# A change to a kernel

A Trainium2 kernel in Tile. Each change is traced through the code before it is run; then its result is given, and at the end why.

## The inputs

From the reference program:

~~~python
D_MODEL = 1024
BATCH = 1
SEQ = 128
DEPTH = 1
DEC_BATCH = 1
DEC_SEQ = 1024
PAST_LEN = 128
GRID_W = 64
HEAD_SIZE = 64
D_RWKV = D_MODEL // 2
N_HEADS_RWKV = D_RWKV // HEAD_SIZE
D_CONV = D_MODEL // 2
CONV_WIDTH = 3
LORA_DECAY = 64
LORA_ICLR = 64
D_FF = 2816
N_DIR = 2
N_MOD = 9
N_NORMS = 6
EPS_RMS = 1e-6
EPS_GN = 64e-5
HALF_STEP = 0.5
D_IN = 4 * D_RWKV + 3 * D_CONV + 2 * D_MODEL
kernel_name = "bidir_rwkv7_shortconv_macaron_prefix_dit_step"
_first_inputs = setup_inputs
_narrow_inputs = setup_inputs
~~~

The reference program's inputs, by name, type and shape:

~~~text
x_prompt: float32 [1, 128, 1024]
x_sample: float32 [1, 1024, 1024]
c: float32 [1, 1024]
state_rwkv: float32 [1, 1, 2, 8, 64, 64]
c_ctx: float32 [1024]
w_mod: float32 [1, 1024, 9216]
b_mod: float32 [1, 9216]
norm_g: float32 [1, 6, 1024]
ffn1_w13: float32 [1, 1024, 5632]
ffn1_w2: float32 [1, 2816, 1024]
ffn2_w13: float32 [1, 1024, 5632]
ffn2_w2: float32 [1, 2816, 1024]
w_in: float32 [1, 1024, 5632]
mu_shift: float32 [1, 2, 2, 1024]
decay_w0: float32 [1, 2, 512]
decay_w1: float32 [1, 2, 1024, 64]
decay_w2: float32 [1, 2, 64, 512]
iclr_a0: float32 [1, 2, 512]
iclr_a1: float32 [1, 2, 1024, 64]
iclr_a2: float32 [1, 2, 64, 512]
k_k: float32 [1, 512]
k_a: float32 [1, 512]
r_k: float32 [1, 8, 64]
gn_gain: float32 [1, 512]
gn_bias: float32 [1, 512]
conv_w: float32 [1, 3, 512]
conv_b: float32 [1, 512]
w_branch_a: float32 [1, 512, 1024]
w_branch_b: float32 [1, 512, 1024]
w_out: float32 [1, 1024, 1024]
~~~

## The kernel

This version passes the check below. Parts that the changes do not touch are left out, as marked.

~~~python
from contextlib import ExitStack
import numpy as np
import concourse.bass as bass
import concourse.tile as tile
from concourse import mybir
from concourse._compat import with_exitstack
F32 = mybir.dt.float32
F32R = mybir.dt.float32r
I32 = mybir.dt.int32
AF = mybir.ActivationFunctionType
ALU = mybir.AluOpType
AX = mybir.AxisListType
PSUM = bass.MemoryType.PSUM
DRAM = bass.MemoryType.DRAM
D = 1024
NCTX = 128
NLAT = 1024
T = NCTX + NLAT
FF = 2816
CDEC = float(np.exp(-0.5))
NT = 3
TW = T // NT
# ... lines 23 to 49 left out
def body(ctx: ExitStack, tc: tile.TileContext, I: dict, y_prompt, y_sample, new_state):
    nc = tc.nc
    V, G, S, PE, SP = nc.vector, nc.gpsimd, nc.scalar, nc.tensor, nc.sync
    def pool(stack, name, bufs=1, space=None):
        kw = {} if space is None else {"space": space}
        return stack.enter_context(tc.tile_pool(name=name, bufs=bufs, **kw))
    per = pool(ctx, "per")
    dram = pool(ctx, "dram", 1, DRAM)
    hp = pool(ctx, "hp")
    wp = {"st": pool(ctx, "wst", 3), "hi": pool(ctx, "whi", 4), "lo": pool(ctx, "wlo", 4)}
    tp = pool(ctx, "tmp", 4)
    tiny = pool(ctx, "tiny", 2)
    psp = pool(ctx, "psum", 2, PSUM)
    rr = [0]
    def pd(name="pd"):
        rr[0] += 1
        tag = ("mm", "sq", "yy", "mm", "sq", "oc")[rr[0] % 6]
        return psp.tile([128, TW], F32, name=name, tag=tag, bufs=1 if tag in ("yy", "oc") else 2)
    def tmp(name, dt=F32, tag="t"):
        return tp.tile([128, TW], dt, name=name, tag=tag)
    cst = per.tile([128, C_N], F32, name="cst")
    SP.dma_start(cst, I["cst"])
# ... lines 72 to 79 left out
    mod = per.tile([128, 72, 2], F32, name="mod")
    sc = per.tile([128, 8, 2], F32, name="sc")
    prm = {}
    def pcol(base, n):
        return par[:, base:base + n]
    NG = pcol(0, 48)
    BM = pcol(48, 72)
    o2 = 128
    W0, A0 = pcol(o2, 8), pcol(o2 + 8, 8)
    KK_, KA_, RK_, GG_, GB_ = (pcol(o2 + 16 + 4 * i, 4) for i in range(5))
# ... lines 90 to 96 stand in the diff
    gd = [dram.tile([128, T], F32, name=f"gd{p}") for p in range(4)]
    gad = [dram.tile([128, T], F32, name=f"gad{m}") for m in range(8)]
    gbd = [dram.tile([128, T], F32, name=f"gbd{m}") for m in range(8)]
    yad = [dram.tile([128, T], F32, name=f"yad{p}") for p in range(4)]
    cbvd = [dram.tile([128, T], F32, name=f"cbvd{j}") for j in range(4)]
    hh, hl = {}, {}
    def h_alloc(k, t):
        hh[k, t] = hp.tile([128, TW], F32R, name=f"hh{k}_{t}", tag=f"hh{k}_{t}")
        hl[k, t] = hp.tile([128, TW], F32R, name=f"hl{k}_{t}", tag=f"hl{k}_{t}")
    def split(hi, lo, src, eng=V):
        S.activation(out=hi, in_=src, func=AF.Copy)
        eng.tensor_tensor(out=lo, in0=src, in1=hi.bitcast(F32), op=ALU.subtract)
    def load_w(src, nk, eng=V):
        out = []
        with tc.high_priority(offset=LEAD):
            for k0 in range(0, nk, 4):
# ... lines 113 to 116 left out
                SP.dma_start(st[:, :n], src[k0 * 128:(k0 + n) * 128].rearrange("(k p) m -> p k m", p=128))
# ... lines 118 to 120 left out
    def dense(ps, w, nk, xs):
        for k in range(nk):
            (hi, lo), (xh, xl) = w[k], xs[k]
            PE.matmul(ps, lo, xh, start=(k == 0), stop=False)
            PE.matmul(ps, hi, xl, start=False, stop=False)
            PE.matmul(ps, hi, xh, start=False, stop=(k == nk - 1))
# ... lines 127 to 130 left out
        tt = tiny.tile([128, 16], F32, name="nt", tag="nt")[:, :n]
        y = tiny.tile([128, 16], F32, name="ny", tag="ny")[:, :n]
        V.tensor_scalar(out=h, in0=x, scalar1=-0.5, scalar2=None, op0=ALU.mult)
        V.tensor_scalar(out=y.bitcast(I32), in0=x.bitcast(I32), scalar1=1, scalar2=None, op0=ALU.arith_shift_right)
        V.tensor_scalar(out=y.bitcast(I32), in0=y.bitcast(I32), scalar1=-1, scalar2=0x5F3759DF, op0=ALU.mult, op1=ALU.add)
# ... lines 136 to 142 left out
        V.tensor_scalar(out=x, in0=ps[:, :n], scalar1=scale, scalar2=eps, op0=ALU.mult, op1=ALU.add)
        return newton(x, n)
    def compact(sq, n, rhs, nr, scale, eps, tag="sc"):
        ps = psp.tile([128, 16], F32, name="cps", tag=tag, bufs=1 if tag == "oc" else 2)
# ... lines 147 to 150 left out
        ps = psp.tile([128, TW], F32, name="bcps", tag="sc")
# ... lines 152 to 154 left out
        S.activation(out=bc, in_=ps, func=AF.Copy)
# ... lines 156 to 195 left out
    def mod_direct(mp, hc):
        ps = psp.tile([128, 512], F32, name="mps", tag="sq")
# ... lines 198 to 202 left out
        row = mp.tile([2, 512], F32, name="mrow", tag="mst", bufs=3)
        S.activation(out=row, in_=ps[0:2], func=AF.Copy)
        ps = psp.tile([128, 4, 2], F32, name="mpt", tag="sq")
# ... lines 206 to 209 left out
        V.tensor_tensor(out=mod[:, j0:j0 + n], in0=ps, in1=BM[:, j0:j0 + n].unsqueeze(2).to_broadcast([128, n, 2]), op=ALU.add)
# ... lines 211 to 231 left out
    def mod_pre(name, n, jscale):
        t_ = per.tile([128, 8, 2], F32, name="g_" + name)
        V.scalar_tensor_tensor(out=t_, in0=chunk_(jscale), scalar=1.0, in1=ng(n), op0=ALU.add, op1=ALU.mult)
        return t_
    def mod_post(name, n, jgate, f):
        t_ = per.tile([128, 8, 2], F32, name="p_" + name)
        V.scalar_tensor_tensor(out=t_, in0=chunk_(jgate), scalar=f, in1=ng(n), op0=ALU.mult, op1=ALU.mult)
        return t_
    GROUPS = [3] * 6 + [4]
    def ffn(ap_, op_, sp, w13, w2, lead, between, done, each=None):
        O = [[op_.tile([128, TW], F32, name=f"o{m}_{t}", tag=f"o{m}_{t}") for t in range(NT)] for m in range(8)]
        ss = [sp.tile([128, TW], F32, name=f"ss{t}", tag=f"ss{t}") for t in range(NT)]
        f0 = 0
        for gi, gn in enumerate(GROUPS):
            first, last = gi == 0, gi == len(GROUPS) - 1
            A = {}
# ... lines 248 to 288 left out
    with ExitStack() as ph:
        op_ = pool(ph, "outp", 1)
        sp = pool(ph, "sp", 1)
        with ExitStack() as p0:
            xr_p = pool(p0, "xr", 2)
            mdp = pool(p0, "md", 4)
            X = [[op_.tile([128, TW], F32, name=f"x{k}_{t}", tag=f"o{k}_{t}") for t in range(NT)] for k in range(8)]
# ... lines 296 to 371 left out
    with ExitStack() as ph:
# ... lines 373 to 377 left out
        def rows_of(name, tag, src, k, eng):
# ... lines 379 to 381 left out
            dst = hp.tile([128, 3, 128], F32, name=name, tag=f"{tag}{k}_0")
# ... lines 383 to 396 left out
        def done(t, O, ss):
            if t == 2:
                rs = compact(ss, 3, ones, 1, 1.0 / D, 1e-6)
                for k in (5, 0, 6, 1, 2, 7, 3, 4):
# ... lines 401 to 407 left out
                    SP.dma_start(y_sample[0, 640:1024, k * 128:(k + 1) * 128].rearrange("(i p) m -> p i m", p=128), ot[k])
                return
            if t == 0:
                for k in range(8):
                    x = tmp("xf")
                    SP.dma_start(x, xd[k][2])
                    xt.append(rows_of("xt", "hh", x, k, S))
            postnorm(t, O, ss, env["p5"], False, False, xpool, sp)
            for i in range(3):
                tt = 3 * t + i
                orow = sp.tile([128, D], F32, name="orow", tag="orow", bufs=2)
                for hf in range(2):
                    ps = psp.tile([128, 4, 128], F32, name="pto", tag="sc")
                    for k in range(4):
                        PE.transpose(ps[:, k], O[hf * 4 + k][t][:, i * 128:(i + 1) * 128], ident)
                    S.activation(out=orow[:, hf * 512:(hf + 1) * 512], in_=ps.rearrange("p a b -> p (a b)"), func=AF.Copy)
                SP.dma_start(y_prompt[0] if tt == 0 else y_sample[0, (tt - 1) * 128:tt * 128], orow)
        ffn(ap_, op_, sp, I["ffn2_w13"][0], I["ffn2_w2"][0], [(0, 1), (2,)], between, done, each)
def mixer(nc, tc, pool, env):
# ... lines 427 to 430 left out
    V, G, S, PE, SP, I = e.V, e.G, e.S, e.PE, e.SP, e.I
    split, load_w, dense, hx, newton, compact = e.split, e.load_w, e.dense, e.hx, e.newton, e.compact
    ident, bones, masks, smask, sel, ones, per = e.ident, e.bones, e.masks, e.smask, e.sel, e.ones, e.per
    unit = e.unit
    ops2 = e.ops2
    opd, vd, bvd, gd, gad, gbd, yad, cbvd, xd = e.opd, e.vd, e.bvd, e.gd, e.gad, e.gbd, e.yad, e.cbvd, e.xd
    hh, hl = e.hh, e.hl
    dram = e.dram
    def small(name, n):
        return per.tile([128, n], F32, name=name)
# ... lines 441 to 450 stand in the diff
        V.memset(fb2[x], -0.5)
        kr = slice(64 - 64 * x, 128 - 64 * x)
        V.tensor_copy(fa2[x][kr], c1[kr])
        V.tensor_copy(fb2[x][kr], c0[kr])
    rk4, gg4, gb4 = small("rk4", 4), small("gg4", 4), small("gb4", 4)
    for dst, src in ((rk4, e.RK_), (gg4, e.GG_), (gb4, e.GB_)):
        V.tensor_scalar(out=dst, in0=src, scalar1=0.25, scalar2=None, op0=ALU.mult)
    cw2, cb2 = small("cw2", 12), small("cb2", 4)
    V.tensor_scalar(out=cw2, in0=e.CW_, scalar1=0.5, scalar2=None, op0=ALU.mult)
    V.tensor_scalar(out=cb2, in0=e.CB_, scalar1=0.5, scalar2=None, op0=ALU.mult)
    w_in = I["w_in"][0]
    NI = 18
    nd = [dram.tile([2, 16, 1024], F32, name=f"nd{i}") for i in range(NI)]
    xdd = [dram.tile([2, 16, 1024], F32, name=f"xdd{i}") for i in range(NI)]
    with ExitStack() as ph:
        st = pool(ph, "scan_static")
        sc = pool(ph, "scan", 1)
        s2 = pool(ph, "scan2", 2)
        q2 = pool(ph, "q2", 2)
        q1 = pool(ph, "q1", 1)
        ps_, tmp = e.psp, e.tmp
        SG = st.tile([128, 4, 65], F32, name="sg")
        YS = st.tile([128, 256], F32, name="ys")
        YL = st.tile([128, 4, 2, 256], F32, name="yl")
        ZV = [st.tile([128, 4, 2, 128], F32, name=f"zv{i}") for i in range(4)]
        UB = [st.tile([128, 2, 128], F32, name=f"ub{i}") for i in range(2)]
        G.memset(SG[:, :, 0:1], 0.0)
        for t_ in UB + [YS]:
            G.memset(t_, 0.0)
        HR = [slice(0, 64), slice(64, 128)]
        def proj(col, evac, ts=range(NT)):
            w = load_w(w_in[:, col:col + 128], 8, G)
            for t in ts:
# ... lines 484 to 505 stand in the diff
            proj(1536 + p * 128, to_dram(gd[p], AF.Tanh, scale=0.5))
        def job_gate(m):
            proj(3584 + m * 128, to_dram(gad[m], AF.Tanh, scale=0.5))
            proj(3584 + 1024 + m * 128, to_dram(gbd[m], AF.Tanh, scale=0.5))
        def job_conv(j):
            u_ = {}
            def ev_cc(t, ps):
                u_[t] = tmp("ccs")
                S.activation(out=u_[t], in_=ps, func=AF.Copy)
            def ev_xc(t, ps):
                u = u_[t]
                V.tensor_tensor(out=u, in0=u, in1=ps, op=ALU.mult)
                c = tmp("cnv")
                S.activation(out=c, in_=u, func=AF.Identity, scale=cw2[:, 4 + j:5 + j], bias=cb2[:, j:j + 1])
                segs = [(0, 1, 128), (128, 4, 64)] if t == 0 else [(0, 6, 64)]
                for o, n, w_ in segs:
                    uu = u[:, o:o + n * w_].rearrange("p (n w) -> p n w", w=w_)
                    cc = c[:, o:o + n * w_].rearrange("p (n w) -> p n w", w=w_)
                    V.scalar_tensor_tensor(out=cc[:, :, 1:], in0=uu[:, :, :w_ - 1], scalar=cw2[:, j:j + 1], in1=cc[:, :, 1:], op0=ALU.mult, op1=ALU.add)
                    V.scalar_tensor_tensor(out=cc[:, :, :w_ - 1], in0=uu[:, :, 1:], scalar=cw2[:, 8 + j:9 + j], in1=cc[:, :, :w_ - 1], op0=ALU.mult, op1=ALU.add)
                u_[t] = c
            def ev_cb(t, ps):
                o = tmp("fso", tag="s")
                V.tensor_tensor(out=o, in0=u_[t], in1=ps, op=ALU.mult)
                SP.dma_start(cbvd[j][:, t * TW:(t + 1) * TW], o)
            proj(2048 + 512 + j * 128, ev_cc)
            proj(2048 + 1024 + j * 128, ev_xc)
            proj(2048 + j * 128, ev_cb)
        def job_lora(d):
            w = s2.tile([128, 8, 128], F32, name="lw", tag="AB0")
            SP.dma_start(w[:, :, 0:64], I["decay_w1"][0, d].rearrange("(k p) m -> p k m", p=128))
            SP.dma_start(w[:, :, 64:128], I["iclr_a1"][0, d].rearrange("(k p) m -> p k m", p=128))
            wb32 = s2.tile([128, 8, 128], F32, name="lwb", tag="AB0")
            for i in range(2):
                mu = e.MU_[:, (d * 2 + i) * 8:(d * 2 + i + 1) * 8].unsqueeze(2).to_broadcast([128, 8, 64])
# ... lines 541 to 543 left out
            def parts(src, p0, t0, p1, t1):
                hi, lo = (p0.tile([128, 8, 128], F32R, name="lph", tag=t0), p1.tile([128, 8, 128], F32R, name="lpl", tag=t1))
# ... lines 546 to 550 left out
            G.memset(w2s, 0.0)
            SP.dma_start(w2s[0:64, 0:4], I["decay_w2"][0, d].rearrange("r (k m) -> r k m", m=128))
            SP.dma_start(w2s[64:128, 4:8], I["iclr_a2"][0, d].rearrange("r (k m) -> r k m", m=128))
            w2 = parts(w2s, sc, "un", sc, "lm")
            zs = YL.rearrange("p b i t -> p (b i t)")
            for t in range(NT):
                ps = ps_.tile([128, TW], F32, name="lz", tag="sc")
                dense(ps, wb, 8, hx(t))
                S.activation(out=zs[:, t * TW:(t + 1) * TW], in_=ps, func=AF.Copy)
            for t in range(NT):
                ps = ps_.tile([128, TW], F32, name="lz", tag="sc")
                dense(ps, wa, 8, hx(t))
                z = tmp("lzs")
                S.activation(out=z, in_=ps, func=AF.Copy)
                for o0, s0, n in shifted(t, d):
                    V.tensor_tensor(out=z[:, o0:o0 + n], in0=z[:, o0:o0 + n], in1=zs[:, s0:s0 + n], op=ALU.add)
                S.activation(out=z[0:64], in_=z[0:64], func=AF.Tanh)
# ... lines 568 to 578 stand in the diff
                a, b = max(t * TW, s0), min((t + 1) * TW, s1)
                if a >= b:
                    continue
                if d == 0:
                    a = max(a, s0 + 1)
                else:
                    b = min(b, s1 - 1)
                out.append((a - t * TW, a - 1 if d == 0 else a + 1, b - a))
# ... lines 587 to 619 stand in the diff
        def stage_v(p, t0, n, zv):
            nb = n // 64
            v = oload(vd[p], t0, n, "lv")
            ps = ps_.tile([128, 4, 64], F32, name="vt", tag="oc", bufs=1)
            for i in range(nb):
                for h in range(2):
                    hr, kr = HR[h], HR[1 - h]
                    PE.matmul(ps[kr, i], v[hr, i * 64:i * 64 + 64], ident[hr, hr], start=True, stop=True)
            for h in range(2):
                S.activation(out=zv[HR[1 - h], 0:nb, p % 2, HR[h]], in_=ps[HR[1 - h], 0:nb], func=AF.Copy)
        def oload(src, t0, n, tag):
            a = q1.tile([128, 256], F32, name=tag, tag=tag)[:, :n]
            SP.dma_start(a, src[:, t0:t0 + n])
            return a
        def zi(g, b):
# ... lines 635 to 643 stand in the diff
            L = q1.tile([128, 4, 65], F32, name="fl", tag="fl")[:, :nb]
            fl = "p s t -> p (s t)"
            V.tensor_tensor_scan(out=L.rearrange(fl), data0=smask[:, :nb * 65], data1=sg.rearrange(fl), initial=0.0, op0=ALU.mult, op1=ALU.add)
            Fd = q1.tile([128, 4, 65], F32, name="ff", tag="ff")[:, :nb]
            S.activation(out=Fd, in_=L, func=AF.Exp, scale=-CDEC)
            Gd = L
            S.activation(out=Gd, in_=L, func=AF.Exp, scale=CDEC)
            if d == 0:
                fa, fr, fb = Fd[:, :, 0:64], Fd[:, :, 1:65], Gd[:, :, 1:65]
            else:
                fa, fr, fb = Gd[:, :, 1:65], Gd[:, :, 0:64], Fd[:, :, 0:64]
# ... lines 655 to 665 stand in the diff
                V.tensor_tensor(out=E[hr, s0:s0 + nb, h, 0:64], in0=kw[hr, h].rearrange(c3, t=64), in1=fa[hr], op=ALU.mult)
                V.tensor_tensor(out=E[hr, s0:s0 + nb, h, 64:128], in0=r[hr].rearrange(c3, t=64), in1=fr[hr], op=ALU.mult)
            mk = masks[d].unsqueeze(1).to_broadcast([128, nb, 128])
            for h in range(2):
                ps = ps_.tile([128, 4, 128], F32, name="scr", tag="sc")
                hr, kr = slice(64 * h, 64 * h + 64), slice(64 - 64 * h, 128 - 64 * h)
                for i in range(nb):
                    PE.matmul(ps[:, i], BK[hr, i].rearrange("p x t -> p (x t)"), E[hr, s0 + i, h], start=True, stop=True)
                V.tensor_tensor(out=TT[hr, s0:s0 + nb], in0=ps[hr, :nb], in1=mk[hr], op=ALU.mult)
                S.activation(out=E[kr, s0:s0 + nb, h], in_=ps[kr, :nb], func=AF.Copy)
                G.tensor_tensor(out=E[kr, s0:s0 + nb, h], in0=E[kr, s0:s0 + nb, h], in1=mk[kr], op=ALU.mult)
            N = q1.tile([128, 4, 32], F32, name="nt_", tag="nt_")[:, :nb]
            for h in range(2):
                for b_ in range(2):
                    S.activation(out=N[quad(h, b_)], in_=TT[quad(h, b_), s0:s0 + nb, 32 * b_:32 * b_ + 32], func=AF.Copy)
            SP.dma_start(diag(nd[it], d, s0, nb), N)
            ps = ps_.tile([128, 4, 128], F32, name="bkt", tag="sc")
            for i in range(nb):
                PE.transpose(ps[:, i], BK[:, i].rearrange("p x t -> p (x t)"), ident)
            S.activation(out=BT[:, s0:s0 + nb], in_=ps[:, :nb], func=AF.Copy)
        def quad(h, b):
            return slice(64 * h + 32 * b, 64 * h + 32 * b + 32)
        def ap_(t_, off, dims):
            return bass.AP(tensor=t_.tensor, offset=t_.offset + off, ap=[list(t_.ap[0])] + [list(x) for x in dims])
        def diag(t_, d, s0, nb):
            return bass.AP(tensor=t_.tensor, offset=t_.offset + (d * 16 + s0 * 4) * 1024, ap=[[32, 128], [4096, nb], [1, 32]])
        def lanes(t_, r, n):
            ps = t_.ap[0][0]
            return bass.AP(tensor=t_.tensor, offset=t_.offset + r * ps, ap=[[4 * ps, 32], [1, n]])
        def solve(A, it):
            un = sc.tile([128, 1152], F32, name="un", tag="un")
            SP.dma_start(un[:, 0:1024], bass.AP(tensor=nd[it].tensor, offset=nd[it].offset, ap=[[1024, 32], [0, 4], [1, 1024]]))
            Lm = sc.tile([128, 1024], F32, name="lm", tag="lm")
            V.tensor_copy(Lm[0:64].rearrange("p (i j) -> p j i", j=32), un[0:64, 0:1024].rearrange("p (a b) -> p a b", b=32))
            S.activation(out=Lm[64:128], in_=un[64:128, 0:1024], func=AF.Copy)
# ... lines 701 to 707 stand in the diff
                V.tensor_tensor(out=pv, in0=a, in1=b, op=ALU.mult)
                V.tensor_reduce(out=out, in_=pv, axis=AX.X, op=ALU.add)
            for m in range(1, 8):
                dot(ap_(X8, m, [(80, 4), (8, 10)]), ap_(Lm, 32 * m, [(264, 4), (0, 10), (1, m + 1)]), ap_(X8, 0, [(80, 4), (8, 10), (1, m + 1)]), (4, 10, m + 1))
            V.tensor_copy(ap_(YS, 0, [(72, 4), (32, 2), (1, 8)]), ap_(X8, 64, [(80, 4), (8, 2), (1, 8)]))
            for B in range(1, 4):
                n, w = 2 * B, 8 * B
                dot(ap_(RR, 0, [(8, n), (1, 8)]), ap_(Lm, 32 * w, [(0, n), (32, 8), (1, w)]), ap_(YS, 0, [(32, n), (0, 8), (1, w)]), (n, 8, w))
                dot(ap_(YS, w, [(32, n), (1, 8)]), ap_(X8, 80 * B, [(0, n), (1, 8), (8, 8)]), ap_(RR, 0, [(8, n), (0, 8), (1, 8)]), (n, 8, 8))
            for r in range(4):
                SP.dma_start(xdd[it].rearrange("d u (b r x) -> (d u) b r x", b=4, r=4)[:, :, r],
                                         lanes(YS, r, 256).rearrange("p (b x) -> p b x", b=4))
# ... lines 720 to 726 stand in the diff
            for h in range(2):
                for b_ in range(2):
                    S.activation(out=blk(T0, h, b_, b_), in_=D0[quad(h, b_)], func=AF.Copy)
            ps = ps_.tile([128, 2, 4, 32], F32, name="trx", tag="sq")
            for s in range(4):
# ... lines 732 to 744 stand in the diff
            ps = ps_.tile([128, 4, 32], F32, name="l64", tag="sq")
            order = [(d, h, d, 1 - d) for d in range(2) for h in range(2)]
            for s in range(4):
                for d, h, b0, b1 in order:
                    PE.matmul(ps[quad(h, b1), s], blk(A["T"][d], h, b0, b1)[:, s], TB[d][quad(h, b0), s], start=True, stop=True)
            S.activation(out=PB, in_=ps, func=AF.Copy)
            ps2 = ps_.tile([128, 4, 32], F32, name="l64b", tag="sq")
            for s in range(4):
                for d, h, b0, b1 in order:
                    PE.matmul(ps2[quad(h, b0), s], PB[quad(h, b1), s], D0[quad(h, b1), s] if d == 0 else blk(T1, h, b1, b1)[:, s], start=True, stop=True)
            for d, h, b0, b1 in order:
                if h:
                    V.tensor_copy(blk(A["T"][d], h, b0, b1), ps2[quad(h, b0)])
                else:
                    S.activation(out=blk(A["T"][d], h, b0, b1), in_=ps2[quad(h, b0)], func=AF.Copy)
        def group(products):
            head = None
            for f in products:
# ... lines 763 to 765 left out
                else:
                    tc.add_manual_dep(ins.ins, head.ins.name, mybir.DependencyInfo(mybir.DependencyClass.NoSync, mybir.DependencyReason.DATA), reason="in a row")
        def cells(w, s):
            return [w[HR[h], s, :, HR[h]] for h in range(2)]
        def spare(d):
            return [UB[d][HR[h], :, HR[h]] for h in range(2)]
        def move(src, dst):
            S.activation(out=dst[0], in_=src[0], func=AF.Copy)
            V.tensor_copy(dst[1], src[1])
        def step(A, chains, first):
            sq = ps_.tile([128, 2, 4, 64], F32, name="sq", tag="sq")
# ... lines 777 to 781 left out
            for c, w, s, Ff, ydst, dst in chains:
                for h in range(2):
                    if dst and Ff is None:
                        S.activation(out=dst[h], in_=cells(w, s)[h], func=AF.Copy)
                    elif dst:
                        for pp in range(2):
                            S.activation(out=dst[h][:, pp], in_=cells(w, s)[h][:, pp], func=AF.Copy, scale=Ff(pp)[HR[h]])
            rz = q1.tile([128, 4, 64], F32, name="rz", tag="rz")
            S.activation(out=rz, in_=sq[:, 0], func=AF.Copy)
            for i in range(4):
                for h in range(2):
                    PE.matmul(yp[HR[h], i], W[i][h], E[i][:, h, 64:128], start=(i == 0), stop=False)
            for i in range(4):
                for h in range(2):
                    PE.matmul(sq[HR[h], 1, i], TT[i][HR[h], 0:64], rz[HR[h], i], start=True, stop=True)
            for d, (c, w, s, Ff, ydst, dst) in enumerate(chains):
                z = cells(w, s)
                S.activation(out=z[1], in_=sq[HR[1], 1, 2 * d:2 * d + 2], func=AF.Copy)
                V.tensor_copy(z[0], sq[HR[0], 1, 2 * d:2 * d + 2])
            bt = [lambda i=i, h=h: PE.matmul(sq[HR[h], 0, i], BT[i][:, HR[h]], W[i][h], start=True, stop=True) for i, h in last if chains[i // 2][-1]]
            yz = [lambda i=i, h=h: PE.matmul(yp[HR[h], i], W[i][h][HR[h]], TT[i][HR[h], 64:128], start=False, stop=(i == 3)) for i in range(4) for h in range(2)]
            group(bt + yz)
            for d, (c, w, s, Ff, ydst, dst) in enumerate(chains):
                for h in range(2):
                    if dst and Ff is None:
                        V.tensor_tensor(out=dst[h], in0=sq[HR[h], 0, 2 * d:2 * d + 2], in1=dst[h], op=ALU.add)
                    elif dst:
                        for pp in range(2):
                            V.scalar_tensor_tensor(out=dst[h][:, pp], in0=sq[HR[h], 0, 2 * d + pp], scalar=Ff(pp)[HR[h]], in1=dst[h][:, pp], op0=ALU.mult, op1=ALU.add)
            for d, (c, w, s, Ff, ydst, dst) in enumerate(chains):
                if first:
                    S.activation(out=ydst, in_=yp[:, 2 * d:2 * d + 2], func=AF.Copy)
                else:
                    V.tensor_tensor(out=ydst, in0=ydst, in1=yp[:, 2 * d:2 * d + 2], op=ALU.add)
        def item_bufs():
            ab = [s2.tile([128, 2, 4, 128], F32, name=f"ab{d}", tag=f"AB{d}") for d in range(2)]
            return {"T": [t_[:, 0] for t_ in ab], "BT": [t_[:, 1] for t_ in ab],
                    "FT": [s2.tile([128, 4], F32, name=f"ft{d}", tag=f"FT{d}") for d in range(2)],
# ... lines 820 to 846 stand in the diff
                for h in range(2):
                    PE.matmul(ps[HR[h]], stt[:, d], ident[:, HR[h]], start=True, stop=True)
                u = cells(ZV[zi(p // 2, 3 * d)], 3 * d)
                for h in range(2):
                    if d == 0:
                        V.tensor_copy(u[h][:, p % 2], ps[HR[h]])
                    else:
                        V.tensor_scalar(out=u[h][:, p % 2], in0=ps[HR[h]], scalar1=A["FT"][1][HR[h], 2 * (p % 2) + 1:2 * (p % 2) + 2], scalar2=None, op0=ALU.mult)
        def decay(A, d, c):
            return lambda pp: A["FT"][d][:, 2 * pp + c:2 * pp + c + 1]
        def seq_latent(g, j, A, nxt):
            if j == 0:
                for pp in range(2):
                    init_state(2 * g + pp, A)
            for t in range(2 * j, 2 * j + 2):
                chains = []
                for d in range(2):
                    c, cn = ((t, t + 1), (15 - t, 14 - t))[d]
                    z = zi(g, c // 4)
                    if t == 8:
                        move(spare(d), cells(ZV[z], c % 4))
                    if d == 0:
                        Ff = decay(A, 0, c % 2)
                    elif c % 2:
                        Ff = decay(A, 1, 0)
                    else:
                        Ff = decay(nxt, 1, 1) if nxt else None
                    dst = None if t == 15 else spare(d) if t == 7 else cells(ZV[zi(g, cn // 4)], cn % 4)
# ... lines 875 to 881 stand in the diff
                    c = (t, 1 - t)[d]
                    u = cells(ZV[z], c)
                    if t:
                        move(spare(d), u)
                    else:
                        for x in u:
                            V.memset(x, 0.0)
                    Ff = decay(A, 0, c) if d == 0 else decay(A, 1, 0) if c else None
                    chains.append((c, ZV[z], c, Ff, YL[:, z, :, c * 64:c * 64 + 64], spare(d)))
                step(A, chains, t == 0)
            for pp in range(2):
# ... lines 893 to 899 stand in the diff
        job_rkv(0, ((0, 1), (2,)))
        with tc.high_priority(offset=20000):
# ... lines 902 to 908 stand in the diff
        late = (5, 6, 7)
        A = {}
        def front(i):
            g, j = items[i]
            A[i] = item_bufs()
            if g < 2:
                stage_b(g, 0, NCTX + j * 128, A[i], i)
                stage_b(g, 1, NCTX + (7 - j) * 128, A[i], i)
            else:
                for d in range(2):
                    stage_b(j, d, 0, A[i], i)
        def ks(g, *bs):
            return [(stage_k, 2 * g + pp, NCTX + b * 256, 256) for b in bs for pp in range(2)]
        def vs(g, *bs):
            return [(stage_v, 2 * g + pp, NCTX + b * 256, 256, ZV[zi(g, b)]) for b in bs for pp in range(2)]
        def fs(g, *bs):
            return [(finish, 2 * g + pp, NCTX + b * 256, 256, YL[:, zi(g, b), pp]) for b in bs for pp in range(2)]
# ... lines 926 to 938 stand in the diff
        def chain():
            return tc.high_priority(offset=40000)
        def beside():
            return tc.high_priority(offset=39300)
        with beside():
            side(before[-1])
        with chain():
            front(0)
            solve(A[0], 0)
        for i, (g, j) in enumerate(items):
            with chain():
# ... lines 950 to 956 stand in the diff
                    solve(A[i + 1], i + 1)
            with tc.high_priority(offset=39900):
                side(before.get(i, ()))
            with beside():
                side(after_.get(i, ()))
            for f, a in fill.get(i, ()):
                f(a)
    with ExitStack() as ph:
        sp = pool(ph, "sp", 1)
        bp = pool(ph, "brp", 1)
        pd, tmp = e.pd, e.tmp
        br = {}
        for nm, src in (("a", yad), ("b", cbvd)):
            for k in range(4):
                for t in range(NT):
                    x = tmp("brl")
                    SP.dma_start(x, src[k][:, t * TW:(t + 1) * TW])
                    hi = bp.tile([128, TW], F32R, name=f"br{nm}{k}{t}h", tag=f"o{k if nm == 'a' else 4 + k}_{t}")
                    lo = bp.tile([128, TW], F32R, name=f"br{nm}{k}{t}l", tag=f"l{nm}{k}_{t}")
# ... lines 976 to 980 left out
        for m in range(8):
            wa = load_w(I["w_branch_a"][0, :, m * 128:(m + 1) * 128], 4)
            wb = load_w(I["w_branch_b"][0, :, m * 128:(m + 1) * 128], 4)
            for t in range(NT):
                pa = pd("pa")
                dense(pa, wa, 4, [br["a", k, t] for k in range(4)])
                pb = pd("pb")
                dense(pb, wb, 4, [br["b", k, t] for k in range(4)])
                ta = tmp("ta", tag="s")
                SP.dma_start(ta, gad[m][:, t * TW:(t + 1) * TW])
                tb = tmp("tb", tag="s")
# ... lines 992 to 997 left out
        ss = [sp.tile([128, TW], F32, name=f"ss{t}", tag=f"ss{t}") for t in range(NT)]
# ... lines 999 to 1034 left out
~~~

## The check

Each version is built for the chip and then run in the instruction-level simulator with its race detector on. The run must end, and the outputs must be finite and agree with the reference within bounds. A version can fail by a data race, a semaphore race, a deadlock, NaN or inf, wrong values, a read of memory that it has not written, or a refusal by the build. The simulator fills memory that was never written with NaN and refuses most reads of bytes that still belong to an earlier tile. Tile gives a tile its slot at its first write; tiles of one tag take their slots in the order in which the code first writes them, while other ready work may be reordered; a deadlock over slots is found when the kernel is built.

## Change 1, to the kernel above

~~~diff
--- before.py
+++ after.py
@@ -90,7 +90,7 @@
     CW_, CB_ = pcol(o2 + 36, 12), pcol(o2 + 48, 4)
     MU_ = pcol(o2 + 52, 32)
     xd = [[dram.tile([128, TW], F32, name=f"xd{k}_{t}") for t in range(NT)] for k in range(8)]
-    ops2 = [dram.tile([128, 7, 2, T], F32, name=f"opd{g}") for g in range(2)]
+    ops2 = [dram.tile([128, 9, 2, T], F32, name=f"opd{g}") for g in range(2)]
     opd = [ops2[p // 2][:, :, p % 2] for p in range(4)]
     vd = [dram.tile([128, T], F32, name=f"vd{p}") for p in range(4)]
     bvd = [dram.tile([128, T], F32, name=f"bvd{p}") for p in range(4)]
@@ -441,10 +441,9 @@
     hw0, ha0 = small("hw0", 8), small("ha0", 8)
     V.tensor_scalar(out=hw0, in0=e.W0, scalar1=0.5, scalar2=None, op0=ALU.mult)
     V.tensor_scalar(out=ha0, in0=e.A0, scalar1=0.5, scalar2=None, op0=ALU.mult)
-    c1, c0, c02 = small("c1", 4), small("c0", 4), small("c02", 4)
+    c1, c0 = small("c1", 4), small("c0", 4)
     V.tensor_scalar(out=c1, in0=e.KA_, scalar1=0.5, scalar2=None, op0=ALU.mult)
     V.tensor_scalar(out=c0, in0=e.KA_, scalar1=-0.5, scalar2=1.0, op0=ALU.mult, op1=ALU.add)
-    V.tensor_scalar(out=c02, in0=c0, scalar1=2.0, scalar2=None, op0=ALU.mult)
     fa2, fb2 = ([small(f"{n}{x}", 4) for x in range(2)] for n in ("fa", "fb"))
     for x in range(2):
         V.memset(fa2[x], -0.5)
@@ -484,22 +483,25 @@
                 ps = ps_.tile([128, TW], F32, name="pj", tag="mm")
                 dense(ps, w, 8, hx(t))
                 evac(t, ps)
-        def to_dram(dst, func=AF.Copy, mk=None, **kw):
+        def to_dram(dst, func=AF.Copy, **kw):
             def f(t, ps):
-                o = mk() if mk else tmp("fso", tag="s")
+                o = tmp("fso", tag="s")
                 S.activation(out=o, in_=ps, func=func, **kw)
                 SP.dma_start(dst[:, t * TW:(t + 1) * TW], o)
             return f
+        def mirrored(p, row, sign, t0, n):
+            t_ = ops2[p // 2]
+            ps = 18 * T
+            return bass.AP(tensor=t_.tensor, offset=t_.offset + 2 * row * T + p % 2 * T + t0, ap=[[64 * ps + 2 * sign * T, 2], [ps, 64], [1, n]])
         def k_to_dram(p):
             def f(t, ps):
                 o = tmp("fso", tag="s")
                 S.activation(out=o, in_=ps, func=AF.Copy)
-                for h in range(2):
-                    SP.dma_start(opd[p][HR[h], 4 - h, t * TW:(t + 1) * TW], o[HR[h]])
+                SP.dma_start(mirrored(p, 5, -1, t * TW, TW), o)
             return f
         def job_rkv(p, parts=(range(NT),)):
             for ts in parts:
-                proj(p * 128, to_dram(opd[p][:, 2]), ts)
+                proj(p * 128, to_dram(opd[p][:, 3]), ts)
                 proj(512 + p * 128, k_to_dram(p), ts)
                 proj(1024 + p * 128, to_dram(vd[p]), ts)
         def job_g(p):
@@ -568,11 +570,28 @@
                 zh = tmp("lzh", F32R)
                 zl = tmp("lzl", F32R)
                 split(zh, zl, z)
-                for i in range(2):
-                    for p in range(4):
-                        ps2 = ps_.tile([128, TW], F32, name="lo2", tag="sq")
-                        dense(ps2, [w2[i * 4 + p]], 1, [(zh, zl)])
-                        to_dram(opd[p][:, ((0, 1), (6, 5))[d][i]], AF.Tanh, mk=lambda: q2.tile([128, 512], F32, name="lfo", tag="bk")[:, :TW], scale=0.5, bias=(hw0, ha0)[i][:, d * 4 + p:d * 4 + p + 1])(t, ps2)
+                for g in range(2):
+                    for i in range(2):
+                        if i == 0:
+                            out = [ztile(3 * g)]
+                        elif g == 0:
+                            out = [ztile(1), ztile(2)]
+                        else:
+                            o = q1.tile([128, 6, 256], F32, name="ops", tag="ops").rearrange("p k t -> p (k t)").rearrange("p (x i t) -> p x i t", x=2, i=2)
+                            out = [o[:, x] for x in range(2)]
+                        for pp in range(2):
+                            p = 2 * g + pp
+                            ps2 = ps_.tile([128, TW], F32, name="lo2", tag="sq")
+                            dense(ps2, [w2[i * 4 + p]], 1, [(zh, zl)])
+                            o = out[0][:, pp] if i == 0 else q2.tile([128, 512], F32, name="lot", tag="bk")[:, :TW]
+                            S.activation(out=o, in_=ps2, func=AF.Tanh, scale=0.5, bias=(hw0, ha0)[i][:, d * 4 + p:d * 4 + p + 1])
+                            if i:
+                                S.activation(out=out[0][:, pp], in_=o, func=AF.Identity, scale=fa2[0][:, p:p + 1], bias=fb2[0][:, p:p + 1])
+                                V.tensor_scalar(out=out[1][:, pp], in0=o, scalar1=fa2[1][:, p:p + 1], scalar2=fb2[1][:, p:p + 1], op0=ALU.mult, op1=ALU.add)
+                        for x, o in enumerate(out):
+                            SP.dma_start(ops2[g][:, (8 * d if i == 0 else 1 + 5 * d + x), :, t * TW:(t + 1) * TW], o)
+        def ztile(z):
+            return ZV[z].rearrange("p s i c -> p (s i c)")[:, 0:2 * TW].rearrange("p (i t) -> p i t", i=2)
         def shifted(t, d):
             out = []
             for s0, s1 in ((0, NCTX), (NCTX, T)):
@@ -587,33 +606,31 @@
             return out
         def stage_k(p, t0, n):
             nt = n // 128
-            r = oload(opd[p][:, 2], t0, n, "or")
+            r = oload(opd[p][:, 3], t0, n, "or")
             k = q1.tile([128, 256], F32, name="ok", tag="ok")[:, :n]
-            for h in range(2):
-                SP.dma_start(k[HR[h]], opd[p][HR[h], 4 - h, t0:t0 + n])
+            SP.dma_start(k, mirrored(p, 5, -1, t0, n))
             v = oload(vd[p], t0, n, "lv")
-            ti0 = oload(opd[p][:, 1], t0, n, "od")
-            ti1 = oload(opd[p][:, 5], t0, n, "oi")
+            f0, f1 = (q1.tile([128, 256], F32, name=f"o{x}", tag=f"o{x}")[:, :n] for x in "di")
+            SP.dma_start(f0, mirrored(p, 2, -1, t0, n))
+            SP.dma_start(f1, mirrored(p, 7, -1, t0, n))
             a = q1.tile([128, 256], F32, name="sa", tag="o1")[:, :n]
             S.activation(out=a, in_=k, func=AF.Square, scale=e.KK_[:, p:p + 1])
             rs = compact(a, nt, sel, 2, 1.0, 1e-12, "oc")
-            rb = q1.tile([128, 2, 2, 64], F32, name="rb", tag="o2")
-            S.activation(out=rb[:, :nt], in_=rs.rearrange("p (i h) -> p i h", h=2).unsqueeze(3).to_broadcast([128, nt, 2, 64]), func=AF.Copy)
+            rb = a.rearrange("p (i h k) -> p i h k", h=2, k=64)
+            V.tensor_copy(rb, rs.rearrange("p (i h) -> p i h", h=2).unsqueeze(3).to_broadcast([128, nt, 2, 64]))
             ps = ps_.tile([128, 256], F32, name="kkb", tag="oc", bufs=1)[:, :n]
             for i in range(nt):
                 PE.transpose(ps[:, i * 128:(i + 1) * 128], rb[:, i].rearrange("p h k -> p (h k)"), ident)
-            kk = q1.tile([128, 256], F32, name="kkn", tag="o3")[:, :n]
+            kk = a
             V.scalar_tensor_tensor(out=kk, in0=k, scalar=e.KK_[:, p:p + 1], in1=ps, op0=ALU.mult, op1=ALU.mult)
-            for h in range(2):
-                SP.dma_start(opd[p][HR[h], 3 + h, t0:t0 + n], kk[HR[h]])
-            b = q1.tile([128, 256], F32, name="sb", tag="o4")[:, :n]
-            G.tensor_tensor(out=b, in0=ti0, in1=ti1, op=ALU.add)
-            S.activation(out=b, in_=b, func=AF.Identity, scale=c1[:, p:p + 1], bias=c02[:, p:p + 1])
-            G.tensor_tensor(out=b, in0=b, in1=k, op=ALU.mult)
+            SP.dma_start(mirrored(p, 4, 1, t0, n), kk)
+            b = f0
+            V.tensor_tensor(out=b, in0=f0, in1=f1, op=ALU.add)
+            V.tensor_tensor(out=b, in0=b, in1=k, op=ALU.mult)
             V.scalar_tensor_tensor(out=b, in0=r, scalar=rk4[:, p:p + 1], in1=b, op0=ALU.mult, op1=ALU.mult)
             ps = ps_.tile([128, 256], F32, name="bon", tag="oc", bufs=1)[:, :n]
             PE.matmul(ps, bones, b, start=True, stop=True)
-            o = q1.tile([128, 256], F32, name="bvo", tag="o1")[:, :n]
+            o = f1
             V.tensor_tensor(out=o, in0=v, in1=ps, op=ALU.mult)
             S.activation(out=o, in_=o, func=AF.Identity, bias=gb4[:, p:p + 1])
             SP.dma_start(bvd[p][:, t0:t0 + n], o)
@@ -635,9 +652,9 @@
             return b if g == 0 else (1, 0, 3, 2)[b]
         def stage_b(g, d, t0, A, it):
             n, nb, s0 = 256, 4, 0
-            ops = q1.tile([128, 5, 256], F32, name="ops", tag="ops")
-            SP.dma_start(ops.rearrange("p k (i t) -> p k i t", i=2), ops2[g][:, 2 * d:2 * d + 5, :, t0:t0 + 128])
-            td, ti, r, kw = (ops[:, 0], ops[:, 1], ops[:, 2], ops[:, 3:5]) if d == 0 else (ops[:, 4], ops[:, 3], ops[:, 0], ops[:, 1:3])
+            ops = q1.tile([128, 6, 256], F32, name="ops", tag="ops")
+            SP.dma_start(ops.rearrange("p k (i t) -> p k i t", i=2), ops2[g][:, 3 * d:3 * d + 6, :, t0:t0 + 128])
+            td, X, r, kw = (ops[:, 0], ops[:, 1:3], ops[:, 3], ops[:, 4:6]) if d == 0 else (ops[:, 5], ops[:, 3:5], ops[:, 0], ops[:, 1:3])
             c3 = "p (s t) -> p s t"
             sg = SG[:, :nb]
             S.activation(out=sg[:, :, 1:65], in_=td.rearrange(c3, t=64), func=AF.Copy, scale=0.5, bias=0.5)
@@ -655,11 +672,8 @@
             E, TT, BT, FT = A["E"][d], A["T"][d], A["BT"][d], A["FT"][d]
             S.activation(out=FT[:, s0:s0 + nb], in_=Fd[:, :, 64], func=AF.Copy)
             BK = q2.tile([128, 4, 2, 64], F32, name="bk", tag="bk")[:, :nb]
-            for pp in range(2):
-                ss = slice(2 * pp, 2 * pp + 2)
-                for x in range(2):
-                    S.activation(out=BK[:, ss, x], in_=ti.rearrange(c3, t=64)[:, ss], func=AF.Identity, scale=fa2[x][:, 2 * g + pp:2 * g + pp + 1], bias=fb2[x][:, 2 * g + pp:2 * g + pp + 1])
-            V.tensor_tensor(out=BK, in0=BK, in1=kw.rearrange("p x (s t) -> p s x t", t=64), op=ALU.mult)
+            c4 = "p x (s t) -> p s x t"
+            V.tensor_tensor(out=BK, in0=X.rearrange(c4, t=64), in1=kw.rearrange(c4, t=64), op=ALU.mult)
             V.tensor_tensor(out=BK, in0=BK, in1=fb.unsqueeze(2).to_broadcast([128, nb, 2, 64]), op=ALU.mult)
             for h in range(2):
                 hr = slice(64 * h, 64 * h + 64)
@@ -701,7 +715,8 @@
             V.memset(ap_(Lm, 0, [(33, 32)]), 1.0)
             X8 = sc.tile([128, 320], F32, name="x8", tag="x8")
             S.activation(out=X8.rearrange("p (b x) -> p b x", b=4), in_=unit.unsqueeze(1).to_broadcast([128, 4, 80]), func=AF.Copy)
-            RR = sc.tile([128, 48], F32, name="rr", tag="rr")
+            tb = sc.tile([128, 4, 4, 32], F32, name="tb", tag="tb")
+            RR = tb[:, 0].rearrange("p s c -> p (s c)")[:, 0:48]
             def dot(out, a, b, dims):
                 n = int(np.prod(dims))
                 pv = ap_(un, 0, [(n // int(np.prod(dims[:k + 1])), dims[k]) for k in range(3)])
@@ -720,7 +735,6 @@
             T0, T1 = A["T"]
             def blk(t_, h, r, c):
                 return t_[quad(h, r), :, 32 * c:32 * c + 32]
-            tb = sc.tile([128, 4, 4, 32], F32, name="tb", tag="tb")
             TB, PB, D0 = [tb[:, d] for d in range(2)], tb[:, 2], tb[:, 3]
             SP.dma_start(D0, diag(xdd[it], 0, 0, 4))
             SP.dma_start(TB[1], diag(xdd[it], 1, 0, 4))
@@ -732,13 +746,13 @@
                 for h in range(2):
                     q = quad(h, 0)
                     PE.matmul(ps[q, 0, s], D0[q, s], ident[q, q], start=True, stop=True)
-            S.activation(out=TB[0][quad(0, 0)], in_=ps[quad(0, 0), 0], func=AF.Copy)
-            V.tensor_copy(TB[0][quad(1, 0)], ps[quad(1, 0), 0])
             for s in range(4):
                 for h in range(2):
                     for b_ in (1, 0):
                         q = quad(h, b_)
                         PE.matmul(ps[q, 1, s], TB[1][q, s], ident[q, q], start=True, stop=True)
+            S.activation(out=TB[0][quad(0, 0)], in_=ps[quad(0, 0), 0], func=AF.Copy)
+            V.tensor_copy(TB[0][quad(1, 0)], ps[quad(1, 0), 0])
             for b_ in (0, 1):
                 S.activation(out=blk(T1, 0, b_, b_), in_=ps[quad(0, b_), 1], func=AF.Copy)
                 V.tensor_copy(blk(T1, 1, b_, b_), ps[quad(1, b_), 1])
@@ -820,27 +834,27 @@
                     "E": [s2.tile([128, 4, 2, 128], F32, name=f"e{d}", tag=f"S{d}") for d in range(2)]}
         def finish(p, t0, n, y):
             nt = n // 128
-            bv = oload(bvd[p], t0, n, "or")
-            tg = oload(gd[p], t0, n, "ok")
+            bv = oload(bvd[p], t0, n, "f1")
+            tg = oload(gd[p], t0, n, "f2")
             ps = ps_.tile([128, 256], F32, name="gm", tag="oc", bufs=1)[:, :n]
             PE.matmul(ps, bones, y, start=True, stop=True)
-            yc = q1.tile([128, 256], F32, name="yc_", tag="o1")[:, :n]
+            yc = q1.tile([128, 256], F32, name="yc_", tag="f3")[:, :n]
             V.scalar_tensor_tensor(out=yc, in0=ps, scalar=-1.0 / 64, in1=y, op0=ALU.mult, op1=ALU.add)
-            a = q1.tile([128, 256], F32, name="ysq", tag="o2")[:, :n]
+            a = q1.tile([128, 256], F32, name="ysq", tag="f4")[:, :n]
             S.activation(out=a, in_=yc, func=AF.Square)
             rs = compact(a, nt, sel, 2, 1.0 / 64, 64e-5, "oc")
-            rb = q1.tile([128, 2, 2, 64], F32, name="rb2", tag="o3")
-            S.activation(out=rb[:, :nt], in_=rs.rearrange("p (i h) -> p i h", h=2).unsqueeze(3).to_broadcast([128, nt, 2, 64]), func=AF.Copy)
+            rb = a.rearrange("p (i h k) -> p i h k", h=2, k=64)
+            V.tensor_copy(rb, rs.rearrange("p (i h) -> p i h", h=2).unsqueeze(3).to_broadcast([128, nt, 2, 64]))
             ps = ps_.tile([128, 256], F32, name="gv", tag="oc", bufs=1)[:, :n]
             for i in range(nt):
                 PE.transpose(ps[:, i * 128:(i + 1) * 128], rb[:, i].rearrange("p h k -> p (h k)"), ident)
             V.tensor_tensor(out=yc, in0=yc, in1=ps, op=ALU.mult)
             V.scalar_tensor_tensor(out=yc, in0=yc, scalar=gg4[:, p:p + 1], in1=bv, op0=ALU.mult, op1=ALU.add)
-            o = q1.tile([128, 256], F32, name="yo", tag="o4")[:, :n]
+            o = tg
             V.scalar_tensor_tensor(out=o, in0=tg, scalar=1.0, in1=yc, op0=ALU.add, op1=ALU.mult)
             SP.dma_start(yad[p][:, t0:t0 + n], o)
         def init_state(p, A):
-            stt = q1.tile([128, 2, 64], F32, name="sti", tag="sti")
+            stt = q1.tile([128, 256], F32, name="sti", tag="f1")[:, 0:128].rearrange("p (d k) -> p d k", d=2)
             SP.dma_start(stt, I["state_rwkv"][0, 0, :, 2 * p:2 * p + 2].rearrange("d h v k -> (h v) d k"))
             for d in range(2):
                 ps = ps_.tile([128, 64], F32, name="u0", tag="sq")
@@ -875,7 +889,7 @@
                     chains.append((c % 2, ZV[z], c % 4, Ff, YL[:, z, :, c % 4 * 64:c % 4 * 64 + 64], dst))
                 step(A, chains, t < 8)
         def seq_ctx(q, A):
-            z = (0, 3)[q]
+            z = (1, 0)[q]
             for t in range(2):
                 chains = []
                 for d in range(2):
@@ -893,7 +907,7 @@
                 for d in range(2):
                     ps = ps_.tile([128, 128], F32, name="sf", tag="sq")
                     PE.transpose(ps, UB[d][:, pp], ident)
-                    o = q1.tile([128, 64], F32, name="sfo", tag="sti")
+                    o = q1.tile([128, 256], F32, name="sfo", tag="f1")[:, 0:64]
                     for h in range(2):
                         V.tensor_copy(o[HR[h]], ps[HR[h], HR[h]])
                     SP.dma_start(e.new_state[0, 0, d, 4 * q + 2 * pp:4 * q + 2 * pp + 2].rearrange("h v k -> (h v) k"), o)
@@ -902,7 +916,7 @@
             job_lora(0)
             job_lora(1)
         job_rkv(1)
-        items = [(g, j) for g in range(2) for j in range(8)] + [(2, 0), (2, 1)]
+        items = [(2, 0)] + [(g, j) for g in range(2) for j in range(8)] + [(2, 1)]
         fill = {0: [(job_rkv, 2)], 1: [(job_rkv, 3), (job_conv, 0)], 2: [(job_g, 0), (job_g, 1)],
                 3: [(job_g, 2), (job_conv, 1)], 4: [(job_g, 3), (job_conv, 2)], 5: [(job_conv, 3), (job_gate, 0)],
                 6: [(job_gate, 1)], 7: [(job_gate, 2)], 8: [(job_gate, 3)], 9: [(job_gate, 4)]}
@@ -926,13 +940,13 @@
         def kc(q):
             return [(stage_k, 2 * q + pp, 0, 128) for pp in range(2)]
         def vc(q):
-            return [(stage_v, 2 * q + pp, 0, 128, ZV[(0, 3)[q]]) for pp in range(2)]
+            return [(stage_v, 2 * q + pp, 0, 128, ZV[(1, 0)[q]]) for pp in range(2)]
         def fc(q):
-            return [(finish, 2 * q + pp, 0, 128, YL[:, (0, 3)[q], pp, 0:128]) for pp in range(2)]
-        before = {-1: ks(0, 0, 3) + vs(0, 0, 3), 0: ks(0, 1, 2) + vs(0, 1, 2), 2: ks(1, 0), 3: ks(1, 3), 4: ks(1, 1), 5: ks(1, 2) + vs(1, 0, 3),
-                  7: vs(1, 1, 2), 9: kc(0), 10: kc(1), 13: vc(0) + vc(1)}
-        after_ = {5: fs(0, 1)[:1], 6: fs(0, 1)[1:] + fs(0, 2)[:1], 7: fs(0, 2)[1:] + fs(0, 0)[:1], 8: fs(0, 0)[1:] + fs(0, 3)[:1], 9: fs(0, 3)[1:],
-                  13: fs(1, 1), 14: fs(1, 2), 15: fs(1, 0), 16: fs(1, 3) + fc(0), 17: fc(1)}
+            return [(finish, 2 * q + pp, 0, 128, YL[:, (1, 0)[q], pp, 0:128]) for pp in range(2)]
+        before = {-1: kc(0) + vc(0) + ks(0, 0, 3) + vs(0, 0, 3), 0: vs(0, 1, 2) + ks(0, 1, 2), 2: ks(1, 0), 3: ks(1, 3), 4: ks(1, 1), 5: ks(1, 2),
+                  6: vs(1, 0, 3), 8: vs(1, 1, 2), 9: kc(1), 14: vc(1)}
+        after_ = {0: fc(0), 6: fs(0, 1)[:1], 7: fs(0, 1)[1:] + fs(0, 2), 8: fs(0, 0)[:1], 9: fs(0, 0)[1:] + fs(0, 3)[:1], 10: fs(0, 3)[1:],
+                  14: fs(1, 1), 15: fs(1, 2), 16: fs(1, 0, 3), 17: fc(1)}
         def side(jobs):
             for f, *a in jobs:
                 f(*a)
@@ -950,7 +964,7 @@
                 if i + 1 < NI:
                     front(i + 1)
                 if g < 2:
-                    seq_latent(g, j, A[i], A.get(i + 1) if j < 7 else None)
+                    seq_latent(g, j, A[i], A[i + 1] if j < 7 else None)
                 else:
                     seq_ctx(j, A[i])
                 if i + 1 < NI:
~~~

### Trace

1. The diff, hunk by hunk.
- `ops2`: 7 rows become 9, and each partition is now 18*T elements.
- Constants: `c02` goes. `c1`, `c0`, `fa2`, `fb2` stay.
- `to_dram` loses `mk`. `mirrored` builds a hand-made DRAM AP. k goes to rows 5/4 and r to row 3.
- `job_lora`: decay goes to row 8*d and two ready factors to rows 1+5d+x, staged in `ZV`, tag "ops" (q1) and tag "bk" (q2).
- `stage_k`: loads factors by `mirrored`, reuses `a`, `f0`, `f1`. Tags o2, o3, o4 go.
- `stage_b`: six rows from 3*d. BK is one product of X and kw.
- `solve`: `RR` becomes a view of `tb`, and the TB[0] evacuation moves after the second matmul set.
- `finish`, `init_state`, `sfo`: tags f1 to f4.
- `seq_ctx`, `vc`, `fc`: slots (1, 0). `items` puts (2,0) first. `before` and `after_` are rewritten; `fill` is context and unchanged.

2. Row map. Do writers and readers agree? For d=0 `3 * d:3 * d + 6` is rows 0..5: td 0, X 1..2, r 3, kw 4..5. For d=1 it is rows 3..8: r at 3, kw 4..5, X 6..7, td 8. The lora index `(8 * d if i == 0 else 1 + 5 * d + x)` gives 0, 1, 2 for d=0 and 8, 6, 7 for d=1. r is written to `opd[p][:, 3]`. They agree.

3. `mirrored`. Its partition step is 18*T, matching 9*2*T. With sign -1, half h sits at row 5-h; with kk at `mirrored(p, 4, 1` half h sits at row 4+h. That is the old 4-h and 3+h moved up by one. The largest element lies in row 5, inside the tensor. Both DMA sides hold 128*n elements, and the SBUF side is a plain [128, n] slice, so the partition rule of the Trainium skill's DMA page, which concerns SBUF-side patterns with later dims stepping partitions, is not touched. `fa2[0]` holds c1 on partitions 64..127, where row 4 holds k; `fa2[1]` on 0..63, where row 5 holds k. The factors fit.

4. Bonus term. `mirrored(p, 2, -1` takes row 2 for half 0 and row 1 for half 1, exactly the c1/c0 factors; row 7 likewise takes 7 and 6. Their sum is c1*(t0+t1)+2*c0, the old expression with `c02`. No lost constant remains in use.

5. Lora staging. `ztile` needs 768 of ZV's 1024 elements. The "ops" tile holds 6*256 = 1536 = 2*2*384. "bk" is 512 elements in both uses, with 384 read. ACT writes half pp of `out[0]` and DVE of `out[1]` for both pp before the DMA, so every byte sent is written. ZV is later overwritten by `stage_v`, in program order after lora on the same tiles, so the dependency exists. Lora's "ops" tiles are also first written ahead of `front(0)`'s in the code, and front(0) needs lora's output anyway.

6. `stage_k` reuse. `compact(a, ...)` reads a before `rb` overwrites it, the transposes read `rb` before `kk = a` overwrites it, and `kk` reads k and ps. `o = f1` is written after f1's only read, the add. All on tracked tiles.

7. `solve`. `RR` takes 48 elements of `tb[:, 0]`'s 128. `TB[0]` is written only after the dots are finished and YS has gone out through `xdd`. The evacuation after both matmul sets only delays a copy of ps[:, 0]. No loss there.

8. Slots of the first item. `before[-1]` runs `kc(0) + vc(0)`, placing v in ZV[1], columns 0..1 of s; `seq_ctx(0)` uses z=1. `before[0]` then runs `vs(0, 1, 2)` over ZV[1] and ZV[2], after seq_ctx(0) in the code. The latent pass first writes YL[:, 1] at t=4, d=0, which is j=2, item 3. `fc(0)` at item 0 reads YL[:, 1] before that. The ordering of y is sound.

9. But what else does `fc(0)` read at item 0? It calls `finish` for p=0 and p=1 on columns 0..127. There: `bv = oload(bvd[p], t0, n, "f1")`, written by `stage_k` from kc(0), present. Then `tg = oload(gd[p], t0, n, "f2")`. Who writes `gd[0]`? The printed writer is `proj(1536 + p * 128, to_dram(gd[p], AF.Tanh, scale=0.5))`, the body of `job_g(p)`. Its calls are in `fill`: `2: [(job_g, 0), (job_g, 1)]`.

10. Unrolled in code order. Before the loop: job_rkv(0), lora(0), lora(1), job_rkv(1), before[-1], front(0), solve. Item 0: front(1), seq_ctx(0), solve, before[0], `side(after_.get(i, ()))` = fc(0), then fill[0] = job_rkv(2). Item 1: fill[1] = job_rkv(3), job_conv(0). Item 2: fill[2] = job_g(0), job_g(1). So the load of gd[0] and gd[1] is traced two items before their first write. Could scheduling priority repair it? Dependencies come from the traced order: the later job_g write becomes a write after that read and must wait for it, so it cannot move ahead. The old table put `fc(0)` at 16, long after item 2. The read reaches a DRAM tile that has no first write yet, hence no data at all.

11. Remaining schedule. fs(0,1) starts at item 6, after fill[2] in the code. job_g(2) and job_g(3) are in fill[3] and fill[4], and fs(1, ...) begins at 14, fc(1) at 17. ZV for group 1: `vs(1, 0, 3)` at 6 refills ZV[1] and ZV[2], whose last group-0 use (t=8..11) is items 5 and 6; `vs(1, 1, 2)` at 8 refills ZV[0] and ZV[3], last used at item 8. `vc(1)` at 14 takes ZV[0], group 1's block 1, last used at t=11, item 14. YL[:, 0] is finished by fs(1,1) at 14, before item 17 overwrites it. These hold. `A[i + 1]` exists for j<7 because front(i+1) ran.

12. Space. "ops" gains 1 KiB and f1..f4 add 4 KiB; o2, o3, o4 drop 3 KiB, sti and rr drop under 1 KiB. The net growth is about 1.3 KiB; the total cannot be formed from the printed parts.

13. Weighing. One fault was found, and it holds on every schedule: `oload(gd[p], ...)` from `after_ = {0: fc(0), ...` precedes `job_g` in fill[2]. The bytes would be NaN, and the first breach is the read itself. The forecast is a failure by reading memory that was never written.

Verdict before the run: it reads memory that it has not written, or goes out of bounds (chance of passing: 4 in 100).

### Result

The version produced NaN or inf.

~~~text
NonfiniteError: gd0_120 has 16384 nan elements, 100%
~~~

## Trying a fix

Steps 9 and 10 found this fault: `gd0_120` is `gd[0]`, and its 16384 NaN elements, 100%, are the 128 by 128 block that `fc(0)` loads before `job_g`. Both need reordering, because item 3 overwrites `YL[:, 1]`.

~~~diff
--- before.py
+++ after.py
@@ -918,5 +918,5 @@
         job_rkv(1)
         items = [(2, 0)] + [(g, j) for g in range(2) for j in range(8)] + [(2, 1)]
-        fill = {0: [(job_rkv, 2)], 1: [(job_rkv, 3), (job_conv, 0)], 2: [(job_g, 0), (job_g, 1)],
+        fill = {0: [(job_rkv, 2)], 1: [(job_rkv, 3), (job_g, 0), (job_g, 1)], 2: [(job_conv, 0)],
                 3: [(job_g, 2), (job_conv, 1)], 4: [(job_g, 3), (job_conv, 2)], 5: [(job_conv, 3), (job_gate, 0)],
                 6: [(job_gate, 1)], 7: [(job_gate, 2)], 8: [(job_gate, 3)], 9: [(job_gate, 4)]}
@@ -946,5 +946,5 @@
         before = {-1: kc(0) + vc(0) + ks(0, 0, 3) + vs(0, 0, 3), 0: vs(0, 1, 2) + ks(0, 1, 2), 2: ks(1, 0), 3: ks(1, 3), 4: ks(1, 1), 5: ks(1, 2),
                   6: vs(1, 0, 3), 8: vs(1, 1, 2), 9: kc(1), 14: vc(1)}
-        after_ = {0: fc(0), 6: fs(0, 1)[:1], 7: fs(0, 1)[1:] + fs(0, 2), 8: fs(0, 0)[:1], 9: fs(0, 0)[1:] + fs(0, 3)[:1], 10: fs(0, 3)[1:],
+        after_ = {2: fc(0), 6: fs(0, 1)[:1], 7: fs(0, 1)[1:] + fs(0, 2), 8: fs(0, 0)[:1], 9: fs(0, 0)[1:] + fs(0, 3)[:1], 10: fs(0, 3)[1:],
                   14: fs(1, 1), 15: fs(1, 2), 16: fs(1, 0, 3), 17: fc(1)}
         def side(jobs):
~~~

`fill[1]` now writes `gd[0]` and `gd[1]` before `after_[2]` reads them, and `fc(0)` still reads `YL[:, 1]` before item 3 overwrites it. `job_rkv(3)` stays ahead of `ks(1, 0)`, and `job_conv(0)` is needed only by the branch phase. No tile grows. Item 3 must now wait for the gate jobs, through tags whose order stays feasible. The remaining risk is a second fault hidden by the early stop, in `solve` or the row aliasing. Chance of passing: 85 in 100.

The patched version passed the check.

The pass confirms the order `fill[1]`, then `fc(0)` at item 2, without a run on a chip. The patch cures the fault and keeps the context item first; `fc(0)` comes two items later in the code. "Both need reordering" is too strong: `job_g(0)` and `job_g(1)` issued ahead of the loop would leave `fc(0)` where it was. The two edits were not tested apart. "Item 3 must now wait for the gate jobs" names too many: by the printed lines `job_g(0)` alone holds it. For `p` = 1, `yc` waits for the one slot of tag "f3", which the `yc` of `p` = 0 keeps until `tg` from `gd[0]` is used; no read of `y` waits for `gd[1]`.

## Why change 1 failed

A DRAM tile holds data only after its writer, and Tile takes dependencies from the traced order, so a write traced later cannot come before an earlier read. Before the change, the context item stood late in `items`, behind the jobs of `fill`. A chip would be harmed: by the code's order the context columns of `yad[0]` and `yad[1]` would be computed from whatever the DRAM held.

The trace in hindsight. Steps 9 and 10 decided it, and the cause they named is the real one.

Step 3, "The largest element lies in row 5": this holds for the k and kk patterns only, since `mirrored(p, 7, -1, t0, n)` starts in row 7; that is still inside nine rows.

Step 13 and the verdict named the wrong kind of failure: the run reports NaN data.

The result leaves the sums of step 12 to the build, which accepted the space. The patched version keeps the nine-row layout, the lora staging, the reused buffers, the early context item and the slots (1, 0), so the risk that the try left open, a second fault in `solve` or the row aliasing, closes for the check.

To carry over. When a change moves a work item earlier, or a job that writes for it later, list every tile that the item and its follow-up jobs read and check that the writes of the bytes read come earlier in the code, including those of jobs in tables the diff leaves unchanged.
